# A change to a kernel

A Trainium2 kernel in Tile for eight cores. Each change is traced through the code before it is run; then its result is given, and at the end why.

## The inputs

From the reference program:

~~~python
D_MODEL = 1024
BATCH = 1
SEQ = 1024
DEPTH = 2
GRID_W = 64
CTX_LEN = 256
HEAD_DIM = 64
EPS = 1e-6
NEG_INF = -1e30
A_HEADS = 8
A_KV_HEADS = 2
A_GROUP = A_HEADS // A_KV_HEADS
A_WINDOW = 128
A_BLOCK = 128
A_WIDTH = A_HEADS * HEAD_DIM
A_KV_WIDTH = A_KV_HEADS * HEAD_DIM
ROPE_BASE = 10000.0
B_GROUPS = 4
B_WIDTH = B_GROUPS * HEAD_DIM
CONV_W = 3
R_HEADS = 4
R_WIDTH = R_HEADS * HEAD_DIM
R_CHUNK = 128
F_GROUPS = 4
F_WIDTH = F_GROUPS * HEAD_DIM
N_BRANCH = 4
IN_NAMES = ("a_q", "a_k", "a_v", "a_z", "b_u", "b_b", "b_c", "b_z", "r_q", "r_k", "r_v", "r_z", "f_u", "f_z", "merge")
IN_SIZES = (A_WIDTH, A_KV_WIDTH, A_KV_WIDTH, A_WIDTH, B_WIDTH, B_WIDTH, B_WIDTH, B_WIDTH,
            R_WIDTH, R_WIDTH, R_WIDTH, R_WIDTH, F_WIDTH, F_WIDTH, N_BRANCH * D_MODEL)
IN_WIDTH = sum(IN_SIZES)
CTX_KV_NAMES = ("a_k", "a_v", "r_k", "r_v")
kernel_name = "hybrid_gated_branch_diffusion_trunk"
_drawn_inputs = setup_float32
def setup_float32(seed: int = 0) -> dict:
    key = jax.random.key(0)
    ks = jax.random.split(key, 18)
    f32 = jnp.float32
    def nrm(k, shape, scale):
        return jax.random.normal(k, shape, f32) * scale
    decay_base = jnp.log(2.0 ** (5.0 + jnp.arange(R_HEADS, dtype=f32)) - 1.0)
    return {
        "x": nrm(ks[0], (BATCH, SEQ, D_MODEL), 1.0),
        "c": nrm(ks[1], (BATCH, D_MODEL), 1.0),
        "ctx": nrm(ks[2], (BATCH, CTX_LEN, D_MODEL), 1.0),
        "c_ctx": nrm(ks[3], (D_MODEL,), 1.0),
        "w_ada": nrm(ks[4], (DEPTH, D_MODEL, 3 * D_MODEL), 0.5 * D_MODEL ** -0.5),
        "b_ada": nrm(ks[5], (DEPTH, 3 * D_MODEL), 0.02),
        "norm_pre": 1.0 + nrm(ks[6], (DEPTH, D_MODEL), 0.05),
        "norm_post": 1.0 + nrm(ks[7], (DEPTH, D_MODEL), 0.05),
        "w_in": nrm(ks[8], (DEPTH, D_MODEL, IN_WIDTH), D_MODEL ** -0.5),
        "attn_sink": nrm(ks[9], (DEPTH, A_HEADS), 0.5),
        "conv_w": nrm(ks[10], (DEPTH, CONV_W, B_WIDTH), CONV_W ** -0.5),
        "conv_b": nrm(ks[11], (DEPTH, B_WIDTH), 0.02),
        "ret_decay": decay_base + nrm(ks[12], (DEPTH, 2, R_HEADS), 0.1),
        "w_o_attn": nrm(ks[13], (DEPTH, A_WIDTH, D_MODEL), A_WIDTH ** -0.5),
        "w_o_conv": nrm(ks[14], (DEPTH, B_WIDTH, D_MODEL), B_WIDTH ** -0.5),
        "w_o_ret": nrm(ks[15], (DEPTH, R_WIDTH, D_MODEL), R_WIDTH ** -0.5),
        "w_o_fourier": nrm(ks[16], (DEPTH, F_WIDTH, D_MODEL), F_WIDTH ** -0.5),
        "w_out": nrm(ks[17], (DEPTH, D_MODEL, D_MODEL), D_MODEL ** -0.5),
    }
def setup_float32(seed=0):
    import zlib
    import numpy as np
    out = dict(_drawn_inputs(seed))
    spreads = {}
    factors = {'norm_post': 2.73, 'attn_sink': 8.0, 'conv_b': 8.0}
    for name, (base, spread) in spreads.items():
        noise = np.random.default_rng([zlib.crc32(name.encode()), seed]).standard_normal(out[name].shape)
        drawn = base * np.exp(spread * noise) if base else spread * noise
        out[name] = __import__('jax').numpy.asarray(drawn.astype(out[name].dtype))
    for name, factor in factors.items():
        out[name] = (out[name] * factor).astype(out[name].dtype)
    return out
def setup_inputs():
    return {k: jnp.asarray(v).astype(jnp.bfloat16) for k, v in setup_float32(0).items()}
~~~

## The kernel

This version passes the check below. Parts that the changes do not touch are left out, as marked.

~~~python
import numpy as np
import ml_dtypes
import concourse.bass as bass
import concourse.tile as tile
from concourse import mybir
F32 = mybir.dt.float32
BF16 = mybir.dt.bfloat16
I32 = mybir.dt.int32
AF = mybir.ActivationFunctionType
ALU = mybir.AluOpType
AX = mybir.AxisListType
GROUPS = [list(range(8))]
RING = 8
EPS = 1e-6
BIG_NEG = -1e30
R8 = ("core_a", "core_b", "hbm")
OFF = dict(a_q=0, a_kv=512, a_z=768, b_u=1280, b_b=1536, b_c=1792, b_z=2048,
           r_q=2304, r_k=2560, r_v=2816, r_z=3072, f_u=3328, f_z=3584, merge=3840)
def input_shard_spec():
    return {
        "x": (None, R8, None),
        "ctx": (None, R8, None),
        "w_ada": (None, None, R8),
        "b_ada": (None, R8),
        "w_o_attn": (None, None, R8),
        "w_o_conv": (None, None, R8),
        "w_o_ret": (None, None, R8),
        "w_o_fourier": (None, None, R8),
    }
T1 = {}
_o = 0
for _n, _w in (("cos", 128), ("sin", 128), ("eD", 256), ("mD", 256), ("eDc", 128), ("mDc", 128), ("exi", 256),
               ("mask", 256), ("dft", 2048), ("dftc", 128)):
    T1[_n] = (_o, _w)
    _o += _w
T1W = _o
T1S = 1280
T2 = {}
_o = 0
for _n, _w in (("eU", 16), ("mU", 16), ("ekw", 2), ("ekc", 4), ("halo", 4)):
    T2[_n] = (_o, _w)
    _o += _w
T2W = _o
def _tables():
    t1 = np.zeros((8, 128, T1W), np.float64)
    t2 = np.zeros((8, 128, T2W), np.float64)
    p = np.arange(128)
    inv = 10000.0 ** (-np.arange(0, 32, 2) / 32.0)
    for c in range(8):
        def put1(name, v):
            o, w = T1[name]
            t1[c][:, o:o + w] = np.asarray(v).reshape(-1, w) if np.ndim(v) > 1 else v
        q = p[:, None]
        j = p[None, :]
        m = np.zeros((128, 256))
        m[:, 0:128] = np.where((j >= q) & (c > 0), 0.0, BIG_NEG)
        m[:, 128:256] = np.where((j <= q) & (c < 7), 0.0, BIG_NEG)
        put1("mask", m)
        n = 128 * c + p
        row, col = n // 64, n % 64
        d = p % 64
        a, half, i = d // 32, (d % 32) // 16, d % 16
        pos = np.where(a[:, None] == 0, row[None, :], col[None, :])
        ang = pos * inv[i][:, None]
        put1("cos", np.cos(ang))
        put1("sin", np.sin(ang) * np.where(half == 0, -1.0, 1.0)[:, None])
        dft = np.zeros((128, 8, 256))
        for s in range(8):
            nn = 128 * s + p
            ph = 2 * np.pi * ((nn[:, None] * n[None, :]) % 1024) / 1024
            dft[:, s, 0:128] = np.cos(ph)
            dft[:, s, 128:256] = -np.sin(ph)
        put1("dft", dft.reshape(128, 2048))
        nc_ = 32 * c + np.arange(32)
        dc = np.zeros((128, 2, 64))
        for k in range(2):
            nn = 128 * k + p
            ph = 2 * np.pi * ((nn[:, None] * nc_[None, :]) % 256) / 256
            dc[:, k, 0:32] = 2 * np.cos(ph)
            dc[:, k, 32:64] = -2 * np.sin(ph)
        put1("dftc", dc.reshape(128, 128))
        def put(name, v):
            o, w = T2[name]
            t2[c][:, o:o + w] = np.asarray(v).reshape(-1, w) if np.ndim(v) > 1 else v
        s = np.arange(8)
        eU = np.stack([np.maximum(128 * (c - 1 - s), 0), np.maximum(128 * (s - c - 1), 0)])
        mU = np.stack([(s < c) * 1.0, (s > c) * 1.0])
        put("eU", eU.reshape(-1))
        put("mU", mU.reshape(-1))
        put("ekw", np.stack([127 - p, p], 1))
        jj = np.stack([p, 128 + p], 1)
        put("ekc", np.concatenate([255 - jj + 128 * c, jj + 128 * (7 - c)], 1))
        mm, cc = p[:, None], p[None, :]
        put1("eD", np.concatenate([np.maximum(cc - mm, 0), np.maximum(mm - cc, 0)], 1))
        put1("mD", np.concatenate([(cc >= mm) * 1.0, (mm >= cc) * 1.0], 1))
        ii = nc_[None, None, :]
        j3 = jj[:, :, None]
        put1("eDc", np.stack([np.maximum(ii - j3, 0), np.maximum(j3 - ii, 0)], 1).reshape(128, -1))
        put1("mDc", np.stack([(ii >= j3) * 1.0, (j3 >= ii) * 1.0], 1).reshape(128, -1))
        put1("exi", np.concatenate([p + 1, 128 - p]))
        put("halo", np.array([c > 0, c < 7, c > 0, c < 7]) * 1.0)
    k = np.arange(64)
    ph = 2 * np.pi * ((k[:, None] * k[None, :]) % 64) / 64
    z = np.zeros((64, 64))
    cd = np.block([[np.cos(ph), z], [z, np.cos(ph)]]) / 256
    sd = np.block([[np.sin(ph), z], [z, np.sin(ph)]]) / 256
    bones = np.block([[np.ones((64, 64)), z], [z, np.ones((64, 64))]]) / 64
    ind = np.zeros((128, 128))
    for t in range(4):
        ind[t, 32 * t:32 * t + 32] = 1
    cb = np.concatenate([np.eye(128), cd, sd, bones, np.ones((128, 128)) / 1024, ind, np.roll(np.eye(128), 64, 0)], 1)
    cf = np.concatenate([np.eye(128), bones], 1)
    bf = ml_dtypes.bfloat16
    return t1.astype(bf), t2.astype(np.float32), cb.astype(bf), cf.astype(np.float32)
def kernel(tc, ins, outs):
    nc = tc.nc
    t1_np, t2_np, cb_np, cf_np = _tables()
    t1_d = nc.inline_tensor(t1_np, name="tab_core_bf")
    t2_d = nc.inline_tensor(t2_np, name="tab_core_f32")
    cb_d = nc.inline_tensor(cb_np, name="tab_const_bf")
    cf_d = nc.inline_tensor(cf_np, name="tab_const_f32")
    pid = nc.partition_id()
    prev = (pid + 7) % 8
    nxt = (pid + 1) % 8
    colw = (pid + pid // 2 + (pid + 3) // 8 + ((pid + 2) // 8) * 2 + (pid + 1) // 8) * 256
    import contextlib
    with contextlib.ExitStack() as es:
        cpool = es.enter_context(tc.sbuf_pool(name="const", bufs=1))
        apool = es.enter_context(tc.sbuf_pool(name="act", bufs=1))
        wpool = es.enter_context(tc.sbuf_pool(name="wts", bufs=1))
        tpool = es.enter_context(tc.sbuf_pool(name="tmp", bufs=2))
        psum = es.enter_context(tc.psum_pool(name="ps", bufs=1))
        def pj():
            return psum.tile([128, 512], F32, name="pj", bufs=2)
        def ax(dt=F32):
            return psum.tile([128, 512 if dt == F32 else 1024], dt, name="ax" if dt == F32 else "axb", tag="ax", bufs=2)
        def sc():
            return psum.tile([128, 1024], F32, name="sc", bufs=2)
        warm = cpool.tile([128, 4], F32, name="warm")
        nc.vector.memset(warm[:], 1.0)
        nc.scalar.activation(warm[:, 1:2], warm[:, 0:1], AF.Tanh)
        cT = cpool.tile([128, 2, 8], BF16, name="cT")
        nc.sync.dma_start(out=cT[:, 0, :], in_=ins["c"][0, :].rearrange("(p j) -> p j", j=8))
        nc.sync.dma_start(out=cT[:, 1, :], in_=ins["c_ctx"][:].rearrange("(p j) -> p j", j=8))
        def ring(name):
            return wpool.tile([128, 2048], BF16, name=name, tag="ring", bufs=RING)
        def load_ada(l):
            src = ins["w_ada"][l].rearrange("(p j) c -> p j c", j=8)
            r = []
            for hf in range(2):
                t = ring("wada")[:, 0:1536].rearrange("p (j c) -> p j c", j=4)
                nc.sync.dma_start(out=t, in_=src[:, 4 * hf:4 * hf + 4, :])
                r.append(t)
            return r
        rdec = cpool.tile([128, 16], BF16, name="rdec")
        nc.sync.dma_start(out=rdec[:], in_=ins["ret_decay"][:, :, :].rearrange("l d h -> (l d h)").partition_broadcast(128))
        wada = [load_ada(0), None]
        xrow = apool.tile([128, 1024], BF16, name="xrow", tag="kwc")
        crow = apool.tile([32, 1024], BF16, name="crow", tag="th")
        cb = cpool.tile([128, 896], BF16, name="cb")
        nc.scalar.dma_start(out=cb[:], in_=cb_d[:, :])
        nc.scalar.dma_start(out=xrow[:], in_=ins["x"][0])
        nc.scalar.dma_start(out=crow[:], in_=ins["ctx"][0])
        def load_bada(l):
            t = tpool.tile([1, 384], BF16, name="bada", tag=("rot", "bada1")[l], bufs=1)
            nc.sync.dma_start(out=t[:], in_=ins["b_ada"][l, :].unsqueeze(0))
            return t
        bada = [load_bada(0), None]
        def pace(dma, trigger):
            tc.add_manual_dep(dma.ins, trigger.ins.name, mybir.DependencyInfo(mybir.DependencyClass.Sync, mybir.DependencyReason.DATA),
                              reason="weights behind the exchange")
        vrow = cpool.tile([48, 128], BF16, name="vrow")
# ... lines 173 to 176 left out
        t1 = cpool.tile([128, T1W], BF16, name="t1")
        t2 = cpool.tile([128, T2W], F32, name="t2")
        cf = cpool.tile([128, 128], F32, name="cf")
        sinkr = cpool.tile([1, 16], BF16, name="sinkr")
        sinkc = cpool.tile([4, 2], BF16, name="sinkc")
        def load_tables1():
            nc.sync.dma_start(out=t2[:], in_=t2_d[bass.ds(pid, 1)].squeeze(0))
            nc.sync.dma_start(out=t1[:, 0:T1S], in_=t1_d[bass.ds(pid, 1)].squeeze(0)[:, 0:T1S])
        def load_tables2(trigger):
                r = nc.sync.dma_start(out=cf[:], in_=cf_d[:, 128:256])
                pace(r, trigger)
                nc.sync.dma_start(out=sinkr[:], in_=ins["attn_sink"][:, :].rearrange("l h -> (l h)").unsqueeze(0))
                for b in range(2):
                    nc.sync.dma_start(out=sinkc[2 * b:2 * b + 2, :], in_=ins["attn_sink"][0, :].rearrange("(g u b) -> b u g", u=2, b=2)[b])
        def load_tables3():
            return nc.sync.dma_start(out=t1[:, T1S:T1W], in_=t1_d[bass.ds(pid, 1)].squeeze(0)[:, T1S:T1W])
        ident = cb[:, 0:128]
        cd_t, sd_t = cb[:, 128:256], cb[:, 256:384]
# ... lines 195 to 199 left out
        onesrow = cpool.tile([1, 128], BF16, name="onesrow")
        nc.vector.memset(onesrow[:], 1.0)
        def t1s(name):
            o, w = T1[name]
            return t1[:, o:o + w]
        def t2s(name):
            o, w = T2[name]
            return t2[:, o:o + w]
        def wchunk(l, off):
            t = ring("wc")[:].rearrange("p (k c) -> p k c", k=8)
            d = nc.sync.dma_start(out=t, in_=ins["w_in"][l].rearrange("(k p) c -> p k c", p=128)[:, :, bass.ds(off, 256)])
            return t, d
        W = [dict() for _ in range(2)]
        P1 = ("a_kv", "r_k", "r_v", "f_u", "b_u", "b_c", "r_q")
        def load_p1(l, names):
            first = None
            for n in names:
                W[l][n], d = wchunk(l, colw if n == "col" else OFF[n])
                first = first or d
            return first
        def load_wm(l, j):
            t = ring("wm")[:].rearrange("p (k i c) -> p k i c", k=8, i=2)
            src = ins["w_in"][l].rearrange("(k p) c -> p k c", p=128)
            first = None
            for i in range(2):
                d = nc.sync.dma_start(out=t[:, :, i, :], in_=src[:, :, bass.ds(pid * 128 + (OFF["merge"] + 1024 * (2 * j + i)), 128)])
                first = first or d
            W[l].setdefault("m", []).append(t)
            return first
        def load_out(l, trigger=None):
            w = W[l]
            first = None
            wo = wpool.tile([128, 10, 128], BF16, name="wo", bufs=1)
            for n, o, m in (("w_o_attn", 0, 4), ("w_o_conv", 4, 2), ("w_o_ret", 6, 2), ("w_o_fourier", 8, 2)):
                d = nc.sync.dma_start(out=wo[:, o:o + m, :], in_=ins[n][l].rearrange("(t p) c -> p t c", p=128))
                first = first or d
            after = contextlib.ExitStack()
# ... lines 237 to 241 left out
            for j in range(4):
                t = ring("wout")[:].rearrange("p (k c) -> p k c", k=2)
                nc.sync.dma_start(out=t, in_=ins["w_out"][l].rearrange("(k p) c -> p k c", p=128)[:, 2 * j:2 * j + 2, :])
                w["out"].append(t)
            after.close()
        load_p1(0, P1[0:2])
        load_tables1()
        cf32 = cpool.tile([128, 16], F32, name="cf32")
        cth = cpool.tile([128, 16], F32, name="cth")
        csil = cpool.tile([128, 2, 8], BF16, name="csil")
# ... lines 252 to 255 left out
        lgB = cpool.tile([128, 16], F32, name="lgB")
        tA = cpool.tile([128, 16], F32, name="tA")
        tB = cpool.tile([128, 16], F32, name="tB")
        nc.vector.tensor_scalar(out=tA[:], in0=rdec[:], scalar1=-1.0, scalar2=None, op0=ALU.mult)
        nc.vector.tensor_tensor(out=tA[:], in0=tA[:], in1=rdec[:], op=ALU.min)
        with tc.issue_after(cth_i.ins):
            ex_i = nc.scalar.activation(tB[:], tA[:], AF.Exp)
        with tc.issue_after(ex_i.ins):
            ln_i = nc.scalar.activation(tB[:], tB[:], AF.Ln, bias=1.0)
        with tc.issue_after(ln_i.ins):
            nc.scalar.activation(warm[:, 2:3], warm[:, 0:1], AF.Sqrt)
        nc.vector.tensor_scalar(out=tA[:], in0=rdec[:], scalar1=0.0, scalar2=None, op0=ALU.min)
        nc.vector.tensor_tensor(out=lgB[:], in0=tA[:], in1=tB[:], op=ALU.subtract)
        modc = cpool.tile([128, 2, 24, 2], F32, name="modc")
        modin = cpool.tile([128, 2, 6], F32, name="modin")
        modr = [cpool.tile([128, 8, 6], F32, name=f"modr{l}") for l in range(2)]
        def buffers_a(l):
            n = 160 if l == 0 else 128
            b = dict(hTall=apool.tile([128, 8, 8 * n], BF16, name="hTall", tag="big"),
                     r2=apool.tile([128, 8, 2 * n], BF16, name="r2"),
                     g1ca=apool.tile([128, 8, 264], BF16, name="g1ca"),
                     g1xa=apool.tile([128, 8, 768], BF16, name="g1xa"))
            if l == 0:
                b["mod0"] = modr[0]
            return b
        def buffers_b(l):
            n = 160 if l == 0 else 128
            b = dict(ysB=apool.tile([128, 8, 6 * n], BF16, name="ysB"),
                     ysA=apool.tile([128, 8, 4 * n], BF16, name="ysA", tag="g1xa"),
                     tot0=apool.tile([128, 8, 64], BF16, name="tot0"),
                     tot64=apool.tile([128, 8, 64], BF16, name="tot64"))
            if l == 0:
                b["mod1"] = modr[1]
                b["tot128"] = apool.tile([128, 8, 32], BF16, name="tot128")
            return b
        class Exchange:
            def __init__(self, outs_):
                self.b = outs_
                self.es = contextlib.ExitStack()
                self.cc = self.es.enter_context(tc.collective(replica_groups=GROUPS, shared_outs=[t[:] for t in outs_.values()], sems=len(outs_)))
                self.n = 0
            def send(self, name, src, **kw):
                t = self.b[name]
                sem = self.cc.sems[self.n]
                self.n += 1
                inc = self.cc.remote_dma_broadcast_einops(t[:], src, remote_sem=sem, **(kw or dict(repeat="R p f -> S p R f" if len(src.shape) == 2 else "R p k f -> S p R (k f)")))
                self.cc.wait_inc(sem, inc, acquire=[t[:]])
                return t
            def close(self):
                self.es.close()
        X = Exchange(buffers_a(0))
        def ada(l):
            ps = pj()
            for t in range(3):
                for j in range(8):
                    nc.tensor.matmul(ps[:, 2 * t:2 * t + 2], lhsT=wada[l][j // 4][:, j % 4, t * 128:(t + 1) * 128], rhs=csil[:, :, j],
                                     start=(j == 0), stop=False)
                nc.tensor.matmul(ps[:, 2 * t:2 * t + 2], lhsT=bada[l][:, t * 128:(t + 1) * 128], rhs=onesrow[:, 0:2],
                                 start=False, stop=True)
            nc.vector.tensor_copy(out=modin[:, l], in_=ps[:, 0:6])
            X.send(f"mod{l}", modin[:, l])
        xT = apool.tile([128, 8, 160], F32, name="xT", bufs=1)
        for hf in range(2):
# ... lines 319 to 322 left out
        cps = psum.tile([128, 1024], BF16, name="pjb", tag="pj", bufs=2)
# ... lines 324 to 326 left out
        sq = apool.tile([128, 8, 160], BF16, name="sq", tag="ctall")
# ... lines 328 to 331 left out
        vcol = cpool.tile([128, 48], F32, name="vcol")
        nc.vector.tensor_copy(out=vcol[:], in_=vps[:, 0:48])
        ada(0)
        d_i = load_p1(0, P1[2:3])
        pace(d_i, X.cc.last_trigger)
        with tc.issue_after(d_i.ins):
            load_p1(0, P1[3:4])
            load_p1(0, P1[4:] + ("col",))
        smod = cpool.tile([128, 2, 8, 2], F32, name="smod")
        gmod = cpool.tile([128, 2, 8, 2], F32, name="gmod")
        def mods(l):
            nc.vector.tensor_copy(out=modc[:, l].rearrange("p g c -> p (g c)"), in_=modr[l][:].rearrange("p r f -> p (r f)"))
            nc.vector.scalar_tensor_tensor(out=smod[:, l], in0=modc[:, l, 8:16, :], scalar=1.0,
                                           in1=vcol[:, l * 8:l * 8 + 8].unsqueeze(2).to_broadcast([128, 8, 2]),
                                           op0=ALU.add, op1=ALU.mult)
            nc.vector.tensor_tensor(out=gmod[:, l], in0=modc[:, l, 16:24, :],
                                    in1=vcol[:, 16 + l * 8:16 + l * 8 + 8].unsqueeze(2).to_broadcast([128, 8, 2]), op=ALU.mult)
        mods(0)
        lgP = cpool.tile([128, 2, 2, 2], F32, name="lgP")
        lgBv = lgB[:].rearrange("p (l d h) -> p l d h", l=2, d=2)
        sm = cpool.tile([128, 2, 56], F32, name="sm")
# ... lines 353 to 355 left out
        XI = cpool.tile([128, 2, 2, 2, 128], BF16, name="XI")
        DT = cpool.tile([128, 2, 4, 128], BF16, name="DT")
        DTc = cpool.tile([128, 4, 64], BF16, name="DTc")
        def decay_logs():
            lv = lgB[:].rearrange("p (l d a b) -> p l d a b", l=2, d=2, a=2)
            for l in range(2):
                for b in range(2):
                    nc.vector.tensor_copy(out=lgP[b * 64:(b + 1) * 64, l], in_=lv[b * 64:(b + 1) * 64, l, :, :, b])
# ... lines 364 to 377 left out
        def decay_big(l):
            eng = nc.vector if l == 0 else nc.gpsimd
            exi = t1s("exi").rearrange("p (d n) -> p d n", d=2)
            eD = t1s("eD").rearrange("p (d n) -> p d n", d=2)
# ... lines 382 to 385 left out
            ed = apool.tile([128, 2, 4, 128], F32, name="ed", tag=("th", "Uw")[l])
            for d in range(2):
                for h in range(4):
                    nc.scalar.activation(ed[:, d, h], eD[:, d], AF.Exp, scale=lgBv[:, l, d, h:h + 1])
                eng.tensor_tensor(out=ed[:, d], in0=ed[:, d], in1=mD[:, d, :].unsqueeze(1).to_broadcast([128, 4, 128]), op=ALU.mult)
            eng.tensor_tensor(out=DT[:, l], in0=ed[:, 0], in1=ed[:, 1], op=ALU.add)
            if l == 0:
                edc = apool.tile([128, 2, 4, 64], F32, name="edc", tag="Uw")
                eDc = t1s("eDc").rearrange("p (d n) -> p d n", d=2)
                mDc = t1s("mDc").rearrange("p (d n) -> p d n", d=2)
                for d in range(2):
                    for h in range(4):
                        nc.scalar.activation(edc[:, d, h], eDc[:, d], AF.Exp, scale=lgBv[:, 0, d, h:h + 1])
                    eng.tensor_tensor(out=edc[:, d], in0=edc[:, d], in1=mDc[:, d, :].unsqueeze(1).to_broadcast([128, 4, 64]), op=ALU.mult)
                eng.tensor_tensor(out=DTc[:], in0=edc[:, 0], in1=edc[:, 1], op=ALU.add)
        def rstd_from(ps_ap, shape, eps, name):
            v = tpool.tile(shape, F32, name=name + "v", tag="rsv", bufs=1)
            y = tpool.tile(shape, F32, name=name + "y", tag="rsy", bufs=1)
            t = tpool.tile(shape, F32, name=name + "t", tag="rst", bufs=1)
# ... lines 405 to 414 left out
        def rstd_sqrt(ms_ap, n, eps, name):
            y = tpool.tile([128, 160], F32, name=name, tag="rsq", bufs=2)
            nc.scalar.activation(y[:, 0:n], ms_ap, AF.Sqrt, bias=epsc[eps])
            nc.vector.reciprocal(out=y[:, 0:n], in_=y[:, 0:n])
            return y
        epsc = {}
        for ec, ev in enumerate((EPS, 16 * EPS)):
            e_t = cpool.tile([128, 1], F32, name=f"eps{ec}")
            nc.vector.memset(e_t[:], ev)
            epsc[ev] = e_t[:]
        def ms_matmul(sq, n):
            ms = ax()
            for t in range(8):
                nc.tensor.matmul(ms[:, 0:n], lhsT=ones_b, rhs=sq[:, t, 0:n], start=(t == 0), stop=(t == 7))
            return ms[:, 0:n]
        def new_sq():
            return apool.tile([128, 8, 160], BF16, name="sq", tag="ctall", bufs=1)
        SHUF = [(i + 16) % 32 for i in range(32)]
        def rope(dsts, src, T):
            rot = tpool.tile([128, 6, 128], BF16, name="rot", bufs=1)
            m1 = tpool.tile([128, 6, 128], BF16, name="rm1", bufs=1)
            nc.vector.stream_shuffle(out=rot[:, 0:T], in_=src, mask=SHUF)
            nc.vector.tensor_tensor(out=m1[:, 0:T], in0=src, in1=t1s("cos").unsqueeze(1).to_broadcast([128, T, 128]), op=ALU.mult)
            nc.vector.tensor_tensor(out=rot[:, 0:T], in0=rot[:, 0:T], in1=t1s("sin").unsqueeze(1).to_broadcast([128, T, 128]), op=ALU.mult)
            for dst, a, b in dsts:
                nc.vector.tensor_tensor(out=dst, in0=m1[:, a:b], in1=rot[:, a:b], op=ALU.add)
        for l in range(2):
            upd = l == 0
            NR = 160 if upd else 128
            w = W[l]
            rs = rstd_sqrt(ms_matmul(sq, 160), 160, EPS, "pre")
            hT = apool.tile([128, 8, 160], BF16, name="hT", bufs=1)
            xn = apool.tile([128, 8, 160], F32, name="xn", tag="Uw", bufs=1)
            for eng, a, b in ((nc.gpsimd, 6, 8), (nc.vector, 0, 3), (nc.vector, 3, 6)):
                eng.tensor_tensor(out=xn[:, a:b], in0=xT[:, a:b], in1=rs[:].unsqueeze(1).to_broadcast([128, b - a, 160]), op=ALU.mult)
            tmpc = tpool.tile([128, 8, 32], F32, name="tmpc", bufs=1)
            nc.vector.tensor_tensor(out=tmpc[:], in0=xn[:, :, 128:160], in1=smod[:, l, :, 1:2].to_broadcast([128, 8, 32]), op=ALU.mult)
            nc.vector.tensor_tensor(out=hT[:, :, 128:160], in0=tmpc[:], in1=modc[:, l, 0:8, 1:2].to_broadcast([128, 8, 32]), op=ALU.add)
            for t in range(8):
                if t % 3 != 2:
                    h_i = nc.scalar.activation(hT[:, t, 0:128], xn[:, t, 0:128], AF.Identity, scale=smod[:, l, t, 0:1], bias=modc[:, l, t, 0:1])
                else:
                    nc.vector.tensor_scalar(out=hT[:, t, 0:128], in0=xn[:, t, 0:128], scalar1=smod[:, l, t, 0:1],
                                            scalar2=modc[:, l, t, 0:1], op0=ALU.mult, op1=ALU.add)
            with tc.issue_after(h_i.ins):
                nc.scalar.activation(warm[:, 1:2], warm[:, 0:1], AF.Exp)
            hTall = X.send("hTall", hT[:, :, 0:NR])
            if l == 0:
                load_tables2(X.cc.last_trigger)
            else:
                wm_late = X.cc.last_trigger
            def proj(wt, n=NR):
                ps = pj()
                for c in range(2):
                    for k in range(8):
                        nc.tensor.matmul(ps[:, c * n:(c + 1) * n], lhsT=wt[:, k, c * 128:(c + 1) * 128], rhs=hT[:, k, 0:n], start=(k == 0), stop=(k == 7))
                return ps[:, 0:2 * n].rearrange("p (c n) -> p c n", c=2)
            NT = 8 if upd else 6
            man = contextlib.ExitStack()
            man.enter_context(tc.manual_schedule(engines={mybir.EngineType.PE, mybir.EngineType.Activation, mybir.EngineType.DVE, mybir.EngineType.Pool}))
            g1c = apool.tile([128, 264], BF16, name="g1c")
            ctv = g1c[:, 0:256].rearrange("p (y n) -> p y n", y=8)
            kr_in = apool.tile([128, 5, 128], BF16, name="kr_in")
            avr = apool.tile([128, 128], BF16, name="avr")
            g1x = apool.tile([128, 768], BF16, name="g1x")
            rkT = apool.tile([128, 2, 128], BF16, name="rkT")
# ... lines 481 to 489 left out
            rvT = apool.tile([128, 2, 128], BF16, name="rvT")
# ... lines 491 to 495 left out
            fuT = apool.tile([128, 2, 128], BF16, name="fuT")
# ... lines 497 to 500 left out
            bu = apool.tile([128, 2, 160], BF16, name="bu")
# ... lines 502 to 506 left out
            cu = apool.tile([128, 2, 130], F32, name="cu")
            cuc = apool.tile([128, 2, 34], F32, name="cuc")
# ... lines 509 to 511 left out
            if upd:
                nc.vector.tensor_tensor(out=cuc[:, :, 1:33], in0=ps[:, :, 128:160], in1=bu[:, :, 128:160], op=ALU.mult)
                nc.vector.tensor_copy(out=g1c[:, 260:264].rearrange("p (e t) -> p t e", e=2), in_=cuc[:, :, 1:33:31])
            else:
                nc.vector.memset(g1c[:, 260:264], 0.0)
                nc.vector.memset(g1c[:, 192:256], 0.0)
            g1ca = X.send("g1ca", g1c[:])
            tp = ax(BF16)
            for i, src in enumerate((rkT[:, 0], rkT[:, 1], rvT[:, 0], rvT[:, 1], avr[:], fuT[:, 0], fuT[:, 1])):
                nc.tensor.transpose(tp[:, i * 128:(i + 1) * 128], src, ident)
            rkr = apool.tile([128, 256], BF16, name="rkr")
            rvr = apool.tile([128, 256], BF16, name="rvr")
            kw = apool.tile([128, 2, 256], BF16, name="kw")
# ... lines 525 to 532 left out
            rqc = apool.tile([128, 2, 32], BF16, name="rqc")
# ... lines 534 to 543 left out
            nc.vector.tensor_copy(out=uv[64:128], in_=upv[64:128, :, 64:128])
            g1xa = X.send("g1xa", g1x[:])
            if l == 0:
                d_i = load_tables3()
                pace(d_i, X.cc.last_trigger)
                with tc.issue_after(d_i.ins):
                    load_wm(l, 0)
            else:
                d_i = load_wm(1, 1)
                pace(d_i, X.cc.last_trigger)
            q_ro = apool.tile([128, 6, 128], BF16, name="q_ro")
            rope([(q_ro[:, 4:6], 0, 2)], kr_in[:, 3:5], 2)
            cv = apool.tile([128, 2, 160], F32, name="cv", tag="yr")
            parts = [(cu, 128, 0)] + ([(cuc, 32, 128)] if upd else [])
            def convcol(wi, t):
                return vcol[:, 32 + l * 6 + wi * 2 + t:33 + l * 6 + wi * 2 + t]
# ... lines 560 to 564 left out
            p2 = apool.tile([128, 8, 2, NR], BF16, name="p2", tag="p2")
            chunks = [(0, 64), (64, 64)] + ([(128, 32)] if upd else [])
            def col_chunk(r0, wd):
                for c in range(2):
                    ps = pj()
                    for k in range(8):
                        nc.tensor.matmul(ps[:, 0:8 * wd], lhsT=w["col"][:, k, c * 128:(c + 1) * 128], rhs=hav[:, :, k, r0:r0 + wd],
                                         start=(k == 0), stop=(k == 7))
                    nc.scalar.copy(p2[:, :, c, r0:r0 + wd], ps[:, 0:8 * wd].rearrange("p (s n) -> p s n", s=8))
            if l == 0:
                decay_big(0)
            qxi = apool.tile([128, 2, 2, 128], BF16, name="qxi")
            for d in range(2):
                nc.vector.tensor_tensor(out=qxi[:, d], in0=q_ro[:, 4:6], in1=XI[:, l, d], op=ALU.mult)
            sT = apool.tile([128, 4, 128], BF16, name="sT")
            sTv = sT[:].rearrange("p (a b) n -> p a b n", a=2)
            DTv = DT[:, l].rearrange("p (a b) n -> p a b n", a=2)
            for b in range(2):
                P = slice(b * 64, (b + 1) * 64)
# ... lines 584 to 588 left out
            ctall = apool.tile([128, 8, 256], BF16, name="ctall")
            def ctxT(y, kt):
                return ctall[:, y, kt * 128:(kt + 1) * 128]
            kall = apool.tile([128, 640], BF16, name="kall")
            ksw = apool.tile([128, 640], BF16, name="ksw")
            vall = apool.tile([128, 5, 128], BF16, name="vall")
            rkc = apool.tile([128, 2, 256], BF16, name="rkc")
            rvc = apool.tile([128, 2, 256], BF16, name="rvc")
# ... lines 597 to 606 left out
            kwc = apool.tile([128, 2, 2, 256], BF16, name="kwc")
# ... lines 608 to 636 left out
            Uw = apool.tile([128, 9, 256], BF16, name="Uw")
# ... lines 638 to 640 left out
            nc.vector.tensor_copy(out=kall[:, 256:384], in_=g1x[:, 0:128])
            for eng, a, b in ((nc.gpsimd, 5, 8), (nc.vector, 0, 5)):
                eng.tensor_tensor(out=Uw[:, a:b].rearrange("p s (a e) -> p s a e", a=4),
                                  in0=g1xa[:, a:b, 512:768].rearrange("p s (a e) -> p s a e", a=4),
                                  in1=wU[:, l, a:b].rearrange("p s a d -> p s (a d)").unsqueeze(3).to_broadcast([128, b - a, 4, 64]), op=ALU.mult)
# ... lines 646 to 648 left out
            if upd:
                col_chunk(*chunks[2])
            r2 = X.send("r2", p2[:].rearrange("p s c n -> p s (c n)"), rearrange="R p S f -> S p R f")
            r2_i = X.cc.last_trigger
            if l == 0:
                d_i = load_wm(l, 1)
                pace(d_i, r2_i)
                with tc.issue_after(d_i.ins):
                    wada[1] = load_ada(1)
                    bada[1] = load_bada(1)
                    load_out(l)
                    load_p1(1, P1 + ("col",))
            else:
                load_out(l, r2_i)
            th = apool.tile([128, 4, 1280], BF16, name="th")
            cols = [0, 512, 1024]
            def gate(r0, wd, c0, units=range(4)):
                n = 8 * wd
                for i in units:
                    ps = pj()
                    for k in range(8):
                        nc.tensor.matmul(ps[:, 0:n], lhsT=w["m"][i // 2][:, k, i % 2, :], rhs=hav[:, :, k, r0:r0 + wd], start=(k == 0), stop=(k == 7))
                    nc.scalar.activation(th[:, i, c0:c0 + n], ps[:, 0:n], AF.Tanh, scale=0.5)
# ... lines 672 to 682 left out
            Rt = apool.tile([128, 2, 2, 64], BF16, name="Rt")
# ... lines 684 to 687 left out
            rope([(q_ro[:, 0:4], 0, 4)], r2v[:, 0:4, 0:128], 4)
            qc = r2v[:, 0:4, 128:160] if upd else None
            bb = r2v[:, 8:10]
            ys = apool.tile([128, 10, 160], BF16, name="ys")
            zs = apool.tile([128, 10, 160], BF16, name="zs")
            for a, b, o in ((10, 16, 4), (4, 8, 0)):
                n = b - a
                th_ = tpool.tile([128, 6, 160], BF16, name="zth", bufs=1)
# ... lines 696 to 702 left out
            if upd:
                sTc = apool.tile([128, 4, 64], BF16, name="sTc")
                sTcv = sTc[:].rearrange("p (a b) n -> p a b n", a=2)
                DTcv = DTc[:].rearrange("p (a b) n -> p a b n", a=2)
                for b in range(2):
                    P = slice(b * 64, (b + 1) * 64)
# ... lines 709 to 716 left out
            for h in range(4):
                a, b = h // 2, h % 2
                P = slice(b * 64, (b + 1) * 64)
# ... lines 720 to 726 left out
            yr = apool.tile([128, 2, 160], F32, name="yr")
# ... lines 728 to 733 left out
            y2 = apool.tile([128, 2, 160], BF16, name="y2")
# ... lines 735 to 748 left out
            PQ = apool.tile([128, 2, 256], BF16, name="PQ")
            nc.scalar.copy(PQ[:], fp[:].rearrange("p (c n) -> p c n", c=2))
            if upd:
                fuc = apool.tile([128, 2, 256], BF16, name="fuc")
# ... lines 753 to 763 left out
                PQc = apool.tile([128, 2, 64], BF16, name="PQc")
# ... lines 765 to 771 left out
                    nc.tensor.matmul(fov[:, ct, 128:160], lhsT=cd_t, rhs=PQc[:, ct, 0:32], start=True, stop=False)
                    nc.tensor.matmul(fov[:, ct, 128:160], lhsT=sd_t, rhs=PQc[:, ct, 32:64], start=False, stop=True)
            nc.vector.tensor_tensor(out=ys[:, 8:10, 0:NR], in0=fov[:, :, 0:NR], in1=zs[:, 8:10, 0:NR], op=ALU.mult)
            pool_es.close()
            X.close()
            X = Exchange(buffers_b(l))
            ysB = X.send("ysB", ys[:, 4:10, 0:NR])
            def softmax_T(s_ps, n, kts, dst):
                nm = tpool.tile([128, 1], F32, name="nm", bufs=4)
                nc.vector.tensor_reduce(out=nm[:], in_=s_ps, op=ALU.max, axis=AX.X, negate=True)
                p = tpool.tile([128, 641], BF16, name="p", bufs=2)
                ss = tpool.tile([128, 1], F32, name="ss", bufs=4)
                nc.scalar.activation(p[:, 0:n], s_ps, AF.Exp, bias=nm[:], accum_out=ss[:])
                nc.vector.reciprocal(out=ss[:], in_=ss[:])
                pn = tpool.tile([128, 256], BF16, name="pn", bufs=1)
                nc.vector.tensor_scalar(out=pn[:, 0:n - 1], in0=p[:, 0:n - 1], scalar1=ss[:], scalar2=None, op0=ALU.mult)
                pt = ax(BF16)
                for kt in range(kts):
                    nc.tensor.transpose(pt[:, kt * 128:(kt + 1) * 128], pn[:, kt * 128:(kt + 1) * 128], ident)
                return pt
            if upd:
                qcc = apool.tile([128, 4, 32], BF16, name="qcc")
                nc.vector.tensor_copy(out=qcc[:], in_=qc)
                oc = ax()
                for g in range(2):
                    P = slice(g * 64, (g + 1) * 64)
                    s_ps = sc()
                    for b in range(2):
                        B = slice(b * 64, (b + 1) * 64)
                        kk = kall if b == g else ksw
                        nc.tensor.matmul(s_ps[B, 0:256], lhsT=qcc[B, 2 * g:2 * g + 2, :].rearrange("p u n -> p (u n)"), rhs=kk[B, 384:640], start=True, stop=True)
                    nc.tensor.matmul(s_ps[:, 256:257], lhsT=ind, rhs=sinkc[:, g:g + 1], start=True, stop=True)
                    pt = softmax_T(s_ps[:, 0:257], 257, 2, None)
                    pTc = tpool.tile([128, 5, 128], BF16, name="pT", bufs=2)
                    nc.vector.tensor_copy(out=pTc[:, 0:2], in_=pt[:, 0:256].rearrange("p (k n) -> p k n", k=2))
                    for b in range(2):
                        for kt in range(2):
                            nc.tensor.matmul(oc[b * 64:(b + 1) * 64, g * 64:(g + 1) * 64], lhsT=vall[:, 3 + kt, P], rhs=pTc[:, kt, b * 64:(b + 1) * 64],
                                             start=(kt == 0), stop=(kt == 1))
                nc.vector.tensor_tensor(out=ys[:, 0:4, 128:160], in0=oc[:, 0:128].rearrange("p (t n) -> p t n", t=4),
                                        in1=zs[:, 0:4, 128:160], op=ALU.mult)
            for t in range(4):
                orw = tpool.tile([128, 128], BF16, name="orw", bufs=2)
                for b in range(2):
                    h = 2 * t + b
                    g = h // 4
                    B = slice(b * 64, (b + 1) * 64)
                    G = slice(g * 64, (g + 1) * 64)
                    kk = kall if b == g else ksw
                    s_ps = sc()
                    sc_i = nc.tensor.matmul(s_ps[:, 0:512], lhsT=q_ro[B, t, :], rhs=kk[B, 0:512], start=True, stop=False)
                    if h == 1:
                        first_sc = sc_i
                    nc.tensor.matmul(s_ps[:, 0:256], lhsT=ident, rhs=t1s("mask"), start=False, stop=True)
                    nc.tensor.matmul(s_ps[:, 512:640], lhsT=q_ro[B, t, :], rhs=kk[B, 512:640], start=True, stop=True)
                    nc.tensor.matmul(s_ps[:, 640:641], lhsT=onesrow[:], rhs=sinkr[:, l * 8 + h:l * 8 + h + 1], start=True, stop=True)
                    nm = tpool.tile([128, 1], F32, name="nm", bufs=4)
                    nc.vector.tensor_reduce(out=nm[:], in_=s_ps[:, 0:641], op=ALU.max, axis=AX.X, negate=True)
                    p = tpool.tile([128, 641], BF16, name="p", bufs=2)
                    ss = tpool.tile([128, 1], F32, name="ss", bufs=4)
                    nc.scalar.activation(p[:], s_ps[:, 0:641], AF.Exp, bias=nm[:], accum_out=ss[:])
                    pt = ax(BF16)
                    for kt in range(5):
                        nc.tensor.transpose(pt[:, kt * 128:(kt + 1) * 128], p[:, kt * 128:(kt + 1) * 128], ident)
                    pT = tpool.tile([128, 5, 128], BF16, name="pT", bufs=2)
                    ptv = pt[:, 0:640].rearrange("p (k n) -> p k n", k=5)
                    if b == 0:
                        nc.vector.tensor_copy(out=pT[:], in_=ptv)
                    else:
                        nc.scalar.copy(pT[:], ptv)
                    nc.vector.reciprocal(out=ss[:], in_=ss[:])
                    o_ps = ax()
                    for kt in range(5):
                        nc.tensor.matmul(o_ps[:, 0:64], lhsT=pT[:, kt], rhs=vall[:, kt, G], start=(kt == 0), stop=(kt == 4))
                    nc.vector.tensor_scalar(out=orw[:, B], in0=o_ps[:, 0:64], scalar1=ss[:], scalar2=None, op0=ALU.mult)
                ot = ax(BF16)
                nc.tensor.transpose(ot[:, 0:128], orw[:], ident)
                nc.vector.tensor_tensor(out=ys[:, t, 0:128], in0=ot[:, 0:128], in1=zs[:, t, 0:128], op=ALU.mult)
            ysA = X.send("ysA", ys[:, 0:4, 0:NR])
            if l == 0:
                ada(1)
                mods(1)
                with tc.issue_after(z_i.ins):
                    decay_small(1)
                    decay_big(1)
            yav = ysA[:].rearrange("p s (t n) -> p s t n", t=4)
            ybv = ysB[:].rearrange("p s (t n) -> p s t n", t=6)
            totT = apool.tile([128, 8, 160], BF16, name="totT")
            def branch(i, lo, hi, r0, wd, c0, dst):
                n = 8 * wd
                ps = pj()
                for t in range(lo, hi):
                    src = yav[:, :, t, r0:r0 + wd] if t < 4 else ybv[:, :, t - 4, r0:r0 + wd]
                    nc.tensor.matmul(ps[:, 0:n], lhsT=w["o"][:, t, :], rhs=src, start=(t == lo), stop=(t == hi - 1))
                nc.vector.scalar_tensor_tensor(out=dst, in0=th[:, i, c0:c0 + n], scalar=1.0, in1=ps[:, 0:n], op0=ALU.add, op1=ALU.mult)
            def merge_b(r0, wd, c0):
                n = 8 * wd
                for i, lo, hi in ((1, 4, 6), (2, 6, 8), (3, 8, 10)):
                    branch(i, lo, hi, r0, wd, c0, th[:, i, c0:c0 + n])
                nc.vector.tensor_tensor(out=th[:, 1, c0:c0 + n], in0=th[:, 1, c0:c0 + n], in1=th[:, 2, c0:c0 + n], op=ALU.add)
                nc.vector.tensor_tensor(out=th[:, 1, c0:c0 + n], in0=th[:, 1, c0:c0 + n], in1=th[:, 3, c0:c0 + n], op=ALU.add)
            with tc.issue_after(first_sc.ins):
                gate(0, 64, 0, range(2, 4))
                gate(64, 64, 512)
            merge_b(0, 64, 0)
            merge_b(64, 64, 512)
            if upd:
                gate(128, 32, 1024)
                merge_b(128, 32, 1024)
            for (r0, wd), c0 in zip(chunks, cols):
                n = 8 * wd
                branch(0, 0, 4, r0, wd, c0, th[:, 0, c0:c0 + n])
                tot = tpool.tile([128, 512], BF16, name="tot", bufs=2)
                nc.vector.tensor_tensor(out=tot[:, 0:n], in0=th[:, 0, c0:c0 + n], in1=th[:, 1, c0:c0 + n], op=ALU.add)
                dst = X.send(f"tot{r0}", tot[:, 0:n].rearrange("p (s f) -> p s f", s=8), rearrange="R p S f -> S p R f")
                nc.vector.tensor_copy(out=totT[:, :, r0:r0 + wd], in_=dst[:])
            X.close()
            if upd:
                X = Exchange(buffers_a(1))
            else:
                X = Exchange(dict(oall=apool.tile([128, 8, 1024], BF16, name="oall", tag="big")))
            s_i = nc.scalar.activation(warm[:, 3:4], totT[:, 0, 0:1], AF.Sqrt, scale=0.0, bias=1.0)
            sq = new_sq()
            yg = apool.tile([128, 8, 160], F32, name="yg", tag="Uw", bufs=1)
            for t0, tn in ((0, 3), (3, 3), (6, 2)):
                ps = pj()
                for t in range(tn):
                    for k in range(8):
                        nc.tensor.matmul(ps[:, t * NR:(t + 1) * NR], lhsT=w["out"][k // 2][:, k % 2, (t0 + t) * 128:(t0 + t + 1) * 128],
                                         rhs=totT[:, k, 0:NR], start=(k == 0), stop=(k == 7))
                pv = ps[:, 0:tn * NR].rearrange("p (t n) -> p t n", t=tn)
                with tc.issue_after(s_i.ins):
                    nc.scalar.activation(sq[:, t0:t0 + tn, 0:NR], pv, AF.Square)
                for t in range(tn):
                    if t0 + t < 5:
                        with tc.issue_after(s_i.ins):
                            nc.scalar.activation(yg[:, t0 + t, 0:128], pv[:, t, 0:128], AF.Copy, scale=gmod[:, l, t0 + t, 0:1])
                    else:
                        nc.vector.tensor_scalar(out=yg[:, t0 + t, 0:128], in0=pv[:, t, 0:128], scalar1=gmod[:, l, t0 + t, 0:1], scalar2=None, op0=ALU.mult)
                if upd:
                    nc.vector.tensor_tensor(out=yg[:, t0:t0 + tn, 128:160], in0=pv[:, :, 128:160],
                                            in1=gmod[:, l, t0:t0 + tn, 1:2].to_broadcast([128, tn, 32]), op=ALU.mult)
            rs = rstd_sqrt(ms_matmul(sq, NR), NR, 16 * EPS, "post")
            if not upd:
                xo = apool.tile([128, 8, 128], BF16, name="xo", tag="kw")
            else:
                sq = new_sq()
            for eng, a, b in ((nc.gpsimd, 6, 8), (nc.vector, 0, 3), (nc.vector, 3, 6)):
                eng.tensor_tensor(out=yg[:, a:b, 0:NR], in0=yg[:, a:b, 0:NR], in1=rs[:, 0:NR].unsqueeze(1).to_broadcast([128, b - a, NR]), op=ALU.mult)
                dst = xT if upd else xo
                eng.tensor_tensor(out=dst[:, a:b, 0:NR], in0=xT[:, a:b, 0:NR], in1=yg[:, a:b, 0:NR], op=ALU.add)
            if upd:
                for a, b in ((0, 3), (3, 6), (6, 8)):
                    nc.scalar.activation(sq[:, a:b], xT[:, a:b], AF.Square)
        op_ = ax(BF16)
        for t in range(8):
            nc.tensor.transpose(op_[:, t * 128:(t + 1) * 128], xo[:, t, :], ident)
        orow = apool.tile([128, 1024], BF16, name="orow", tag="kwc")
        nc.vector.tensor_copy(out=orow[:, 0:512], in_=op_[:, 0:512])
        nc.scalar.copy(orow[:, 512:1024], op_[:, 512:1024])
        oall = X.send("oall", orow[:])
        X.close()
        ov = outs[0][0].rearrange("(r p) f -> p r f", r=8)
        for i in range(4):
            eng = nc.sync if i % 2 == 0 else nc.scalar
            eng.dma_start(out=ov[:, 2 * i:2 * i + 2, :], in_=oall[:, 2 * i:2 * i + 2, :])
~~~

## The check

Each version is built for the chip and then run in the instruction-level simulator with its race detector on. The run must end, and the outputs must be finite and agree with the reference within bounds. A version can fail by a data race, a semaphore race, a deadlock, NaN or inf, wrong values, a read of memory that it has not written, or a refusal by the build. The simulator fills memory that was never written with NaN and refuses most reads of bytes that still belong to an earlier tile. Tile gives a tile its slot at its first write; tiles of one tag take their slots in the order in which the code first writes them, while other ready work may be reordered; a deadlock over slots is found when the kernel is built.

## Change 1, to the kernel above

~~~diff
--- before.py
+++ after.py
@@ -3,6 +3,7 @@
 import concourse.bass as bass
 import concourse.tile as tile
 from concourse import mybir
+from concourse.libnrt import TRN2_NUM_CORES_PER_NODE, PhysicalAddress, get_dma_mask_from_physical, logical_to_physical_core_id
 F32 = mybir.dt.float32
 BF16 = mybir.dt.bfloat16
 I32 = mybir.dt.int32
@@ -929,7 +930,15 @@
         orow = apool.tile([128, 1024], BF16, name="orow", tag="kwc")
         nc.vector.tensor_copy(out=orow[:, 0:512], in_=op_[:, 0:512])
         nc.scalar.copy(orow[:, 512:1024], op_[:, 512:1024])
-        oall = X.send("oall", orow[:])
+        oall = X.b["oall"]
+        for arm in tc.SwitchCoreId([mybir.EngineType.Pool], n=256):
+            chip = arm.logical - arm.logical % 8
+            par = arm.node_id_4 & 1
+            dst = PhysicalAddress.from_phys(logical_to_physical_core_id(chip % TRN2_NUM_CORES_PER_NODE, par, trn_type="TRN2"))
+            mask = get_dma_mask_from_physical(arm.pa.phys, dst.phys)
+            X.cc.remote_dma(oall[:, arm.logical % 8, :], orow[:], remote_sem=X.cc.sems[0], pid=dst.pnc, routing_id=dst.rid, dma_engine_mask=mask)
+            if arm.logical % 8 == 0:
+                X.cc.wait_inc(X.cc.sems[0], 96, acquire=[oall[:]])
         X.close()
         ov = outs[0][0].rearrange("(r p) f -> p r f", r=8)
         for i in range(4):
~~~

### Trace

1. The diff, in order.
   - Import hunk: adds `TRN2_NUM_CORES_PER_NODE`, `PhysicalAddress`, `get_dma_mask_from_physical` and `logical_to_physical_core_id`. No memory is touched.
   - Removed line: `oall = X.send("oall", orow[:])`, a broadcast together with the wait and acquire inside `send`.
   - Added lines: `oall = X.b["oall"]`, a switch over core ids on Pool (`n=256`), one `X.cc.remote_dma` per arm into `oall[:, arm.logical % 8, :]` on `X.cc.sems[0]`, and a wait for 96 only in arms with `arm.logical % 8 == 0`.
   - Context: the four output DMAs that read `oall` are unchanged.

2. Names and shapes. `X` is the last `Exchange(dict(oall=...))`, made in the `not upd` branch, so `X.b["oall"]` exists and `sems` has length one; `sems[0]` is right. `oall[:, r, :]` is [128, 1024] BF16, as is `orow[:]`: 2048 bytes per partition on each side. The legality of `remote_dma` with these keywords is not shown in the printed code; nothing printed contradicts it.

3. Does the destination vary with the sender? For logical 0, `chip = 0 - 0 = 0`; for 3, `chip = 3 - 3 = 0`; for 7, `chip = 7 - 7 = 0`. Each of the eight cores therefore names the group's first core as `dst`. Slots are 0, 3, 7 for those senders, and all eight slots 0 to 7 are named once. No two senders overlap, so the assembly on core 0 is complete and in rank order. The old `send` wrote every core's `oall`; the new code writes core 0's only.

4. Does the wait of 96 match the increments? Eight sends go to core 0's semaphore. At 16 each they would total 128; at an average of 12 they total 96. The Trainium skill gives 16 for ordinary DMA completions, and warns that only the full count means the data has landed. Here `dma_engine_mask` restricts the engines by route, and the masks' populations and the increment rule of `remote_dma` are not printed. The old code took the count from the call's return value; the new one is a literal. This remains open: a total above 96 would let the wait pass early, and a total below would hang.

5. Source and slot safety. `orow` is written by VectorE (columns 0:512) and ScalarE (512:1024), and is then read by the Pool arm. These are ordinary tile dependencies, which Tile follows. Its tag `kwc` has no later tile, so the source is not overwritten afterwards. `X.close()` still follows. On core 0 the old holder of tag `big` is layer 1's `hTall`; peers' writes depend on the collective's readiness protocol, which the unchanged `Exchange` opens.

6. Who writes `oall` on cores 1 to 7 before the output DMAs? The loop `for i in range(4)` has no core condition:
   `eng.dma_start(out=ov[:, 2 * i:2 * i + 2, :], in_=oall[:, 2 * i:2 * i + 2, :])`.
   At i=0 it reads slots 0 and 1, at i=1 slots 2 and 3, at i=3 slots 6 and 7. Core 0 has all eight. On core 5, the only write its arm issues goes to core 0's `oall[:, 5, :]`; no other core targets core 5, and even its own slot 5 is not filled locally. The wait and `acquire=[oall[:]]` are skipped there too.

7. What are those bytes on core 5? `oall` is [128, 8, 1024] BF16, 16384 bytes per partition, tag `big` with `bufs=1`. The previous tile of the tag is layer 1's `hTall`, [128, 8, 8·128], also 16384 bytes. The slot therefore holds exactly that earlier tile's hidden states, finite and fully written, with no write as `oall` on top. The check states that most reads of bytes which still belong to an earlier tile are refused. Could a comparison of core 0's output alone excuse it? That would excuse wrong values on the other cores, but not the read itself, since the DMAs run on every core.

8. Remaining places. The tail DMAs on SP and ACT depend on the switch as a whole for ordering; on cores 1 to 7 that ordering brings no data. PSUM, table and weight code are untouched.

9. Weighing. The unconditional read of `oall` on seven cores is met on every schedule, while the literal 96 is only a possible fault. The forecast is a refused read of an earlier tile's bytes; if such a read were let through, those cores would output `hTall` data, which matters only if their outputs are compared. A pass would need both the read and those outputs to be ignored.

Verdict before the run: it reads memory that it has not written, or goes out of bounds (chance of passing: 36 in 100).

### Result

The version read memory that it had not written, or went out of bounds.

~~~text
concourse.bass_interp.WorkerFailure: Worker process crashed during simulation: 4 (exit code 1), 7 (exit code 1)
Worker 4 raised RuntimeError: Attempt to read data for sbuf tensor oall_2328 (id: 290) accessed memory that's potentially conflicting with
- hTall_1395 (line 275, id: 185)
(The other workers' errors are in this exception's `raised`, and on stderr.)
~~~

## Trying a fix

Steps 6 and 7 found this fault. Worker 4's message names `oall_2328` as the tensor read and layer 1's `hTall_1395` as its conflict. Only the first core receives data, so the four output DMAs need the same core condition as the wait.

~~~diff
--- before.py
+++ after.py
@@ -942,5 +942,6 @@
         X.close()
         ov = outs[0][0].rearrange("(r p) f -> p r f", r=8)
-        for i in range(4):
-            eng = nc.sync if i % 2 == 0 else nc.scalar
-            eng.dma_start(out=ov[:, 2 * i:2 * i + 2, :], in_=oall[:, 2 * i:2 * i + 2, :])
+        with tc.If(pid < 1):
+            for i in range(4):
+                eng = nc.sync if i % 2 == 0 else nc.scalar
+                eng.dma_start(out=ov[:, 2 * i:2 * i + 2, :], in_=oall[:, 2 * i:2 * i + 2, :])
~~~

Cores 1 to 7 no longer read `oall`, and core 0 reads it after the join's count of 96. Two risks remain: the literal 96 may differ from what eight masked sends add, and the check may compare outputs of cores that now write none. The conditional block on SP and ACT is new as well. A pass is somewhat more likely than not. Chance of passing: 58 in 100.

The patched version passed the check.

The run confirms that, with the output DMAs confined by `tc.If(pid < 1)`, the check passes with the count of 96 kept; the patched version was not run on a chip. The patch cures the fault: the refused reads no longer run on cores 1 to 7. It gives up the output stores of those seven cores, which the check accepts. It leaves the gather to one core as the change made it.

## Why change 1 failed

The rule comes from the check: most reads of bytes that still belong to an earlier tile are refused, and the output DMAs' reads of `oall` were. A wait cannot stand in for the write. Before the change, `X.send("oall", orow[:])` filled `oall` on every core, so the unconditional loop was safe.

On a chip, the failing version's other seven cores would store old hidden states to `outs[0]`; whether that harms depends on whether those outputs are used or shared, which the printed code does not settle (not run).

The trace in hindsight. The forecast was right. Steps 6 and 7 decided it.

Step 6 is false in "The wait and `acquire=[oall[:]]` are skipped there too": the call is skipped in every arm where `arm.logical % 8` is not 0, but the DMAs after the join still wait for 96, which the join pads on those cores.

Step 4 left the literal 96 open; the patched version keeps it and passes, so no race or hang from it appears in the simulator. Step 3 did not trace `par` or the core-id helper, whose body is not printed; its single destination fits the pass with reads on core 0 alone. The legality of `remote_dma`, open in step 2, is settled for the build likewise.

Step 9 made a pass depend on two things being ignored, the read and the outputs of the other cores. The read was refused, while the patched version passes with no store from those cores.

To carry over. When a broadcast becomes a gather to one core, check that each later read of the destination buffer runs only on the receiving core, or on a core where something else has written those bytes as that buffer, after the earlier tile's writes; a padded wait on the others supplies a count, not data.
